# A change to a kernel

A Trainium2 kernel in raw Bass. Each change is traced through the code before it is run; then its result is given, and at the end why.

## The inputs

From the reference program:

~~~python
D_MODEL = 2048
BATCH = 1
SEQ = 256
DEPTH = 2
N_MIXERS = 2
ROPE_THETA = 500000.0
NORM_EPS = 1e-6
BLOCK = 128
POS_OFFSET_MAX = 1024
NEG_INF = -1e30
MLA_HEADS = 16
MLA_Q_RANK = 512
MLA_KV_RANK = 512
MLA_NOPE = 128
MLA_ROPE = 64
MLA_V = 128
MLA_WIDTH = MLA_HEADS * MLA_V
MLA_IN = MLA_Q_RANK + MLA_KV_RANK + MLA_ROPE + MLA_WIDTH
SWA_Q_HEADS = 32
SWA_KV_HEADS = 4
SWA_GROUP = SWA_Q_HEADS // SWA_KV_HEADS
SWA_HEAD_DIM = 64
SWA_WINDOW = 128
SWA_ROPE_DIM = SWA_HEAD_DIM // 4
SWA_WIDTH = SWA_Q_HEADS * SWA_HEAD_DIM
SWA_KV_WIDTH = SWA_KV_HEADS * SWA_HEAD_DIM
SWA_IN = SWA_WIDTH + 2 * SWA_KV_WIDTH + SWA_WIDTH
N_MLA = (DEPTH + 1) // 2
N_SWA = DEPTH // 2
DEPTH_2 = 1
MIX_WIDTH = D_MODEL
ATTN_HEAD_DIM = 128
ATTN_WIDTH = MIX_WIDTH // 2
ATTN_HEADS = ATTN_WIDTH // ATTN_HEAD_DIM
MOBA_BLOCK = 256
MOBA_TOPK = 3
MOBA_QCHUNK = 32
REL_BUCKETS = 32
REL_MAX_DIST = 128
SSM_WIDTH = MIX_WIDTH - ATTN_WIDTH
SSM_HEAD_DIM = 64
SSM_HEADS = SSM_WIDTH // SSM_HEAD_DIM
def setup_inputs(seed=0):
    out = dict(first_inputs(seed))
    for name, value in second_inputs(seed + 1).items():
        if name != "x":
            out[name + "_2"] = value
    return out
def setup_inputs(seed=0):
    import zlib
    import numpy as np
    out = dict(_drawn_inputs(seed))
    spreads = {}
    factors = {'mla_q_norm': 6.856,
     'mla_kv_norm': 4.163,
     'swa_sinks': 2.814,
     'ssm_conv_b_2': 2.707,
     'ssm_norm_w_2': 3.454,
     'ln_mix_post_2': 3.477,
     'ln_ffn_pre_2': 3.283,
     'ffn_conv_b_2': 3.521,
     'ln_ffn_post_2': 4.87}
    for name, (base, spread) in spreads.items():
        noise = np.random.default_rng([zlib.crc32(name.encode()), seed]).standard_normal(out[name].shape)
        drawn = base * np.exp(spread * noise) if base else spread * noise
        out[name] = jnp.asarray(drawn.astype(out[name].dtype))
    for name, factor in factors.items():
        out[name] = (out[name] * factor).astype(out[name].dtype)
    return out
~~~

## The kernel

This version passes the check below. Parts that the changes do not touch are left out, as marked.

~~~python
import math
from contextlib import ExitStack
import numpy as np
import concourse.bass as bass
from concourse import mybir
F32 = mybir.dt.float32
F32R = mybir.dt.float32r
I32 = mybir.dt.int32
ALU = mybir.AluOpType
ACT = mybir.ActivationFunctionType
AX = mybir.AxisListType
P = 128
SEQ = 256
TT = SEQ // P
D = 2048
DC = D // P
# ... lines 17 to 22 left out
LEAD = 3
# ... lines 24 to 38 left out
T_C = 0
T_KR = T_C + 16
# ... lines 41 to 55 left out
FIRST_IN = ((T_C, 0), (T_KR, 16), (T_MLAO + LEAD, 0), (T_KV, 16), (T_SWAO + LEAD, 0), (T_XBC, 16),
            (T_OUT + LEAD, 0), (T_UP, 16), (T_DOWN + LEAD, 0))
# ... lines 58 to 60 left out
def absolute(tile, i, n):
    return tile + (i * n if isinstance(i, int) else n)
def by_turns(*runs):
    return [(g, j) for g, first, last in runs for j in range(first, last)]
# ... lines 65 to 72 stand in the diff
C_INV = C_CAUSAL + P
C_ONEHOT = C_INV + 4
C_ALL = C_ONEHOT + 384
V_LN0, V_LN1, V_QN, V_KVN, V_MIX, V_FFN, V_SSMN, V_XB = 0, 16, 32, 36, 40, 56, 72, 80
V_SLOT0 = 92
def shape_constants():
    c = np.zeros((P, C_ALL), np.float32)
    c[:, C_ID:C_ID + P] = np.eye(P)
# ... lines 81 to 88 left out
    r = np.arange(P)
    c[:, C_MDIAG:C_MDIAG + P] = np.where(r[None, :] > r[:, None], MASK, 0.0)
    c[:, C_MPREV:C_MPREV + P] = np.where(r[None, :] <= r[:, None], MASK, 0.0)
    c[:, C_CAUSAL:C_CAUSAL + P] = np.where(r[None, :] >= r[:, None], 1.0, 0.0)
    for col, rot in ((0, ROPE_D), (1, SWA_ROPE)):
        inv = np.float32(THETA) ** (-np.arange(0, rot, 2, dtype=np.float32) / np.float32(rot))
# ... lines 95 to 116 left out
def wait(eng, sem, count):
    if isinstance(count, int) and count <= 0:
        return
    eng.wait_ge(sem, count)
def after(eng, sem, count):
    eng.wait_ge(sem, count + 1)
class Chain:
    def __init__(self, sem, eng):
        self.sem, self.eng, self.base, self.off, self.loop = sem, eng, 0, 0, 0
    def enter(self, i, per):
        self.i, self.loop, self.base, self.off = i, per, self.base + self.off, 0
    def leave(self, times):
        assert self.off == self.loop, f"{self.sem}: {self.off} signals in a body, not {self.loop}"
        self.base, self.off, self.loop = self.base + times * self.loop, 0, 0
    def done(self, ins):
        ins.then_inc(self.sem, 1)
        self.off += 1
        at = self.base + self.off
        self.eng.wait_ge(self.sem, at if not self.loop else at + self.i * self.loop)
def program(nc, a, out, toeplitz):
# ... lines 137 to 140 left out
    def sem(name):
        return persistent.enter_context(nc.semaphore(name))
    with ctx:
# ... lines 144 to 146 left out
        x = sb("x", [P, TT, D])
        nx = sb("nx", [P, TT, D])
        hTh = sb("hT_high", [P, DC, SEQ], F32R)
        hTl = sb("hT_low", [P, DC, SEQ], F32R)
        c_sb = nx[:, :, 0:2 * RANK]
        swa_diag = nx[:, 0, 1024:1280].rearrange("p (t n) -> p t n", t=TT)
        swa_ones = nx[:, 1, 1024:1152]
        swa_r = nx[:, 0, 1536:1792]
        cst = sb("constants", [P, C_ALL])
        colv = sb("column_vectors", [P, 6, 96])
        ss = sb("sum_squares", [P, 4])
# ... lines 158 to 165 left out
        gbc = sb("gain_rows", [P, D])
# ... lines 167 to 173 left out
        yTh = sb("yT_high", [P, DC, SEQ], F32R, att)
        yTl = sb("yT_low", [P, DC, SEQ], F32R, att)
# ... lines 176 to 181 left out
        nb = sb("neg_max", [P, 2, 2], F32, att)
        rs = sb("row_sum", [P, 2, 2], F32, att)
        es = sb("sink_exp", [P, 2, 2], F32, att)
        sd = sb("sink_distance", [P, 2, 2], F32, att)
# ... lines 186 to 191 stand in the diff
        sins = sb("sin_swa", [P, SEQ], F32, a1)
        s0 = ExitStack()
        posi = sb("positions_i", [P, SEQ], I32, s0)
        ang = sb("angle", [P, SEQ], F32, s0)
# ... lines 196 to 206 left out
        k_sin, sinm = q_twice[:, 0, :], q_twice[:, 1, :]
# ... lines 208 to 260 left out
        banks = [bank[0][:, :], bank[1][:, :], bank[2][:, :], bank[3][:, :], sc[:, 0, :], sc[:, 1, :],
                 b6[:, :], b7[:, :]]
# ... lines 263 to 276 left out
        def side_by_side(tile, chunks, n, wide):
            both = whi(tile)[:, 0:chunks * 2 * wide].rearrange("p (c h n) -> p c h n", c=chunks, h=2)
# ... lines 279 to 281 left out
        NARROW = {T_KR: (8, ROPE_D, ROPE_D), T_KR + 1: (8, ROPE_D, ROPE_D)}
        def column(slot, at):
            return colv[:, slot, at:at + 1] if isinstance(at, int) else colv[:, slot, bass.ds(at, 1)]
        raw_loaded = [sem(f"raw_loaded{s}") for s in range(SLOTS)]
        high_made, low_made, tiles_used = sem("high_made"), sem("low_made"), sem("tiles_used")
# ... lines 287 to 292 stand in the diff
        cols_done, trig_angle, trig_done = sem("cols_done"), sem("trig_angle"), sem("trig_done")
        ss_done, rstd_done = sem("ss_done"), sem("rstd_done")
        sq_done, mix_sq, eps_added = sem("sq_done"), sem("mix_sq"), sem("eps_added")
        last_gained = sem("last_gained")
        tr_done, hh_done, hl_done = sem("tr_done"), sem("hh_done"), sem("hl_done")
        x_done, groups_out, gained, residual = sem("x_done"), sem("groups_out"), sem("gained"), sem("residual")
        last_rows_high = sem("last_rows_high")
        diag_done, r_psum, r_done = sem("diag_done"), sem("r_psum"), sem("r_done")
        c_ss, c_rstd, c_scaled = sem("c_ss"), sem("c_rstd"), sem("c_scaled")
        c_tr, c_hh, c_hl = sem("c_tr"), sem("c_hh"), sem("c_hl")
        kr_done, dt_placed = sem("kr_done"), sem("dt_placed")
        dve_chain, act_chain, pool_chain = sem("dve_chain"), sem("act_chain"), sem("pool_chain")
        def names(prefix, *what):
            return {w: sem(f"{prefix}_{w}") for w in what}
# ... lines 307 to 312 left out
        sm = names("ssm", "xr", "conv_in", "conv", "tanh", "xbc", "cb_done", "dt_exp", "dt_ln", "dt_x", "acs", "cols", "rb_cleared", "xs_psum",
                   "xs_out", "cb_psum", "acs_out", "bcast", "seg", "exp", "m_ready", "y_psum", "y_out",
                   "gated", "ss", "rstd", "yn", "y_tr", "y_high", "y_low")
# ... lines 316 to 326 left out
        def _(sp):
            def load(tile, source, shape=(2, 512), i=0, n=0):
                s = tile % SLOTS
                if tile >= SLOTS:
                    sp.wait_ge(low_made, tile - SLOTS + 1 + i * n)
                c, w = shape
                sp.dma_start(raw[s][:, 0:c * w].rearrange("p (c n) -> p c n", c=c), source).then_inc(raw_loaded[s], 16)
            x_rows = a["x"].rearrange("(t p) d -> p t d", p=P)
# ... lines 335 to 348 stand in the diff
                load(T_KR + j, wv["w_c"][:, 8 * j:8 * j + 8, 1024:1088], (8, 64))
            for j in range(4):
                load(T_MLA + j, wv["w_c"][:, 4 * j:4 * j + 4, 1088:1344], (4, 256))
            for j in range(2):
# ... lines 353 to 355 left out
            with sp.Fori(1, 8) as i:
# ... lines 357 to 362 left out
            def out_projection(tile, w, order):
                for k, (g, j) in enumerate(order):
                    load(tile + k, wv[w][:, 2 * j:2 * j + 2, g * 512:(g + 1) * 512])
                with sp.Fori(0, 2) as i:
# ... lines 367 to 371 left out
            with sp.Fori(0, 4) as i:
# ... lines 373 to 377 left out
            with sp.Fori(0, 3) as i:
# ... lines 379 to 382 left out
            with sp.Fori(0, 4) as i:
# ... lines 384 to 388 left out
            with sp.Fori(0, UP_GROUPS) as i:
# ... lines 390 to 394 left out
            with sp.Fori(0, FC // 4) as i:
                for j in range(8):
                    load(T_DOWN + j, rows_of[:, bass.ds(i, 1), j % 4, j // 4, :], (1, TILE), i, 8)
            for b in range(8):
                sp.wait_ge(ff["fin"], b + 1)
                t, g = b // 4, b % 4
                sp.dma_start(out[t * P:(t + 1) * P, g * 512:(g + 1) * 512],
                             x[:, t, g * 512:(g + 1) * 512]).then_inc(stored, 16)
            sp.wait_ge(stored, 8 * 16)
        @block.tensor
        def _(pe):
# ... lines 406 to 422 left out
            def tile_b(tile, outs, chunks, per, act_h, act_l, first_chunk, last_chunk, i=0, n=0, offs=None):
                ready(tile, i, n)
                for at, chunk in enumerate(chunks):
                    for b, to in enumerate(outs):
# ... lines 427 to 429 left out
            def tile_a(tile, outs, chunks, per, act_h, act_l, first_chunk, last_chunk, i=0, n=0, clear=(True, True)):
                ready(tile, i, n)
                for at, chunk in enumerate(chunks):
                    for t, to in enumerate(outs):
                        last = block_a(to, (tile, i, n), span(at * per, per), chunk, t, act_h, act_l,
                                       chunk == first_chunk and clear[t], chunk == last_chunk)
                last.then_inc(tiles_used, 1)
            def f32mm(to, lhsT, rhs, start=True, stop=True):
# ... lines 438 to 454 stand in the diff
                for b in (2 * g, 2 * g + 1):
                    to = banks[TURN_BANKS[k][b]]
                    for c in range(2):
                        for t in range(TT):
                            last = flip(to[:, c * SEQ + t * P:c * SEQ + (t + 1) * P],
                                        src[:, t, (2 * b + c) * P:(2 * b + c + 1) * P])
                    last.then_inc(tr_done, 1)
# ... lines 462 to 466 left out
            def out_tile(tile, g, j):
                u = g % 2
                tile_a(tile, [banks[2 * u], banks[2 * u + 1]], (2 * j, 2 * j + 1), 512, yTh, yTl, 0, DC - 1)
# ... lines 470 to 476 left out
            def pair_transposed(st, p):
# ... lines 478 to 481 left out
                for n in range(6):
                    to = banks[6][:, n * P:(n + 1) * P] if n < 4 else banks[7][:, (n - 2) * P:(n - 1) * P]
                    last = flip(to, prob[:, n // 3, n % 3 * P:(n % 3 + 1) * P])
                last.then_inc(st["pt_ready"], 1)
            def probs_transposed(st, p, second, second_free=None):
# ... lines 487 to 489 left out
                for h, to in enumerate((banks[6], second)):
                    for b in range(3):
                        last = flip(to[:, b * P:(b + 1) * P], prob[:, h, b * P:(b + 1) * P])
                last.then_inc(st["pt_ready"], 1)
            def warm(n):
                for _ in range(n):
                    flip(banks[7][:, 0:P], ident)
            def first_tile(g, j):
                if g == 0:
# ... lines 499 to 518 stand in the diff
            last.then_inc(first_r_psum, 1)
            def narrow_tile(tile, to, chunks, n, wide):
                ready(tile)
                both = whi(tile)
                for at, chunk in enumerate(chunks):
                    w = both[:, 2 * wide * at:2 * wide * at + wide + n]
                    nc.tensor.matmul(to[0:wide + n, :], w, hTh[:, chunk, :], start=chunk == 0, stop=False, skip_group_check=True)
                    last = nc.tensor.matmul(to[0:n, :], w[:, 0:n], hTl[:, chunk, :], start=False, stop=chunk == DC - 1,
# ... lines 527 to 530 left out
            def first_gate(j):
                tile_b(T_MLA + j, [banks[5][:, 0:SEQ], banks[5][:, SEQ:2 * SEQ]], range(4 * j, 4 * j + 4), 256,
                       hTh, hTl, 0, DC - 1)
# ... lines 534 to 539 left out
            for b in range(4):
                for c in range(2):
                    for t in range(TT):
                        k = 2 * b + c
                        last = flip(c_banks[b][:, c * SEQ + t * P:c * SEQ + (t + 1) * P], c_sb[:, t, k * P:(k + 1) * P])
# ... lines 545 to 548 left out
            def mla_step(i, project, attend):
# ... lines 550 to 608 left out
                if project and not gated_first:
                    for j in range(2):
                        tile_b(T_MLA + 4 + j, [banks[0][:, 0:SEQ], banks[0][:, SEQ:2 * SEQ]], range(4 * j, 4 * j + 4), 256,
                               hTh, hTl, 0, DC - 1, i, n)
# ... lines 613 to 615 left out
                if project and not gated_first:
                    for j in range(2, 4):
                        tile_b(T_MLA + 4 + j, [banks[0][:, 0:SEQ], banks[0][:, SEQ:2 * SEQ]], range(4 * j, 4 * j + 4), 256,
                               hTh, hTl, 0, DC - 1, i, n)
                out_tiles(6, 8)
            def weighted_values(st, p, v=None):
# ... lines 622 to 626 left out
                for h in range(2):
                    dims = slice(P * h, P * h + P)
# ... lines 629 to 642 left out
            for j in range(8):
                if j == 2:
                    turn_swa(3)
                pe.wait_ge(hl_done, 8 + max(j + 1, 6))
                ready(T_KV + j)
                for at in range(2):
                    for b in range(2):
                        block_b(banks[4][:, b * SEQ:(b + 1) * SEQ], (T_KV + j,), span(at * 512 + b * P, P), 2 * j + at,
                                hTh, hTl, j + at + b == 0, 2 * j + at == DC - 1)
                    for t in range(TT):
                        last = block_a(banks[5][:, t * SEQ:(t + 1) * SEQ], (T_KV + j,), span(at * 512 + 256, 256), 2 * j + at,
                                       t, hTh, hTl, j + at + t == 0, 2 * j + at == DC - 1)
                last.then_inc(tiles_used, 1)
            roots_as_row(1, banks[7], swa_ones, swa_diag)
            def swa_scores(i, m):
# ... lines 658 to 660 left out
                for first, q, nk in ((0, 0, P), (P, 1, SEQ)):
                    for h in range(2):
                        half = slice(64 * h, 64 * h + 64)
# ... lines 664 to 679 left out
            def swa_step(i, project, attend):
                n = 16
                def tiles(*js):
# ... lines 683 to 760 left out
            def xbc_step(i):
                for u in range(2):
                    pe.wait_ge(sm["xr"], i * 2 + (u + 1))
                    for j in range(4):
                        if isinstance(i, int) and u == 0:
                            if j == 1:
                                turn_mix(3)
                            pe.wait_ge(hl_done, 16 + 2 * j + 2)
# ... lines 769 to 830 left out
            def moba_step(i, project, attend):
# ... lines 832 to 843 left out
                def tiles(*js):
                    for j in js:
# ... lines 846 to 848 left out
                        k, part = j // 4, j % 4
# ... lines 850 to 860 left out
                if project:
# ... lines 862 to 874 left out
                    tiles(6, 7)
                    if first:
                        pe.wait_ge(sm["dt_x"], 1)
                    tiles(8, 9, 10)
# ... lines 879 to 881 left out
                    tiles(11, 12, 13, 14)
                    ssm_mix(i, 1)
                    tiles(15)
                else:
                    pe.wait_ge(sm["y_out"], 8)
                    after(pe, mb["y_split"], 3)
                    tiles(0, 1, 2)
# ... lines 889 to 891 left out
                    tiles(3, 4)
                    weighted_values(mb, i - 1, vm2)
                    tiles(5)
                    ssm_turned()
                    after(pe, mb["y32_done"], 4)
                    tiles(6, 7)
                    for b in range(4):
                        pe.wait_ge(sm["y_low"], b + 1)
                        tiles(8 + 2 * b, 9 + 2 * b)
# ... lines 901 to 905 left out
            def turn_ffn(*bs):
                for b in bs:
                    pe.wait_ge(x_done, b + 1)
                    if b >= 6:
                        pe.wait_ge(hl_done, 24 + b - 5)
                    to = banks[TURN_BANKS[3][b]]
                    for c in range(2):
                        for t in range(TT):
                            last = flip(to[:, c * SEQ + t * P:c * SEQ + (t + 1) * P],
                                        x[:, t, (2 * b + c) * P:(2 * b + c + 1) * P])
                    last.then_inc(tr_done, 1)
            def first_up_tile(j):
                ready(T_UP + j)
                for half in range(2):
                    pe.wait_ge(hl_done, 24 + 2 * j + half + 1)
                    for at in (2 * half, 2 * half + 1):
                        for b in range(2):
                            chunk = 4 * j + at
                            last = block_b(banks[0][:, b * SEQ:(b + 1) * SEQ], (T_UP + j,), span(at * 256 + b * P, P),
                                           chunk, hTh, hTl, chunk == 0 and b == 0, chunk == DC - 1)
# ... lines 926 to 928 left out
            def up_step(i):
                for u in range(2):
                    pe.wait_ge(ff["ups"], i * 2 + (u + 1))
                    for half in range(2):
                        to = banks[2 * u + half]
                        for j in range(4):
# ... lines 935 to 939 left out
                            tile_b(T_UP + 8 * u + 4 * half + j, [to[:, 0:SEQ], to[:, SEQ:2 * SEQ]],
                                   range(4 * j, 4 * j + 4), 256, hTh, hTl, 0, DC - 1, i, 16)
            for _ in range(30):
                flip(banks[4][:, 0:P], ident)
# ... lines 944 to 959 left out
            def down_rows(i, j, t):
# ... lines 961 to 964 left out
                for k in range(2):
                    to = banks[4 * t + 2 * half + k]
                    first = isinstance(i, int) and i == 0 and chunk == 0
                    w = slice(k * 512, (k + 1) * 512)
# ... lines 969 to 991 left out
        def _(act):
# ... lines 993 to 996 left out
            def split(tile, i=0, n=0):
                tile += LEAD
                s = tile % SLOTS
                act.wait_ge(raw_loaded[s], 16 * (tile // SLOTS + 1) + i * (n // SLOTS * 16))
                if tile >= SLOTS:
                    act.wait_ge(tiles_used, tile - SLOTS + 1 + i * n)
                if n == 0 and tile in NARROW:
                    chunks, width, wide = NARROW[tile]
                    nc.scalar.copy(side_by_side(tile, chunks, width, wide)[0],
                                   raw[s][:, 0:chunks * width].rearrange("p (c n) -> p c n", c=chunks)).then_inc(high_made, 1)
                    return
                nc.scalar.copy(whi(tile, i, n), raw[s][:, :]).then_inc(high_made, 1)
            squared = [0]
            def group_squares(g, src, to, sums):
                cols = slice(g * 512, (g + 1) * 512)
                wait(act, sq_done, squared[0])
                squared[0] += 1
                for t in range(TT):
                    last = nc.scalar.activation(to[t], src[:, t, cols].rearrange("p (a n) -> p a n", a=2), ACT.Square,
# ... lines 1016 to 1021 stand in the diff
                ends = [order.index((0, 7)), order.index((1, 7)), 23, 31]
                for n in range(first - 1, 32 + LEAD):
                    if first <= n < 32:
                        split(tile + n)
                    if n in TURN_AT:
                        chunks_high(k, col, TURN_AT[n])
                    for g in range(4):
                        if n == ends[g] + LEAD:
                            act.wait_ge(groups_out, done_before + g + 1)
                            group_squares(g, x, in_prob, sq)
                            if with_gain:
                                act.wait_ge(gained, g + 1)
                                group_squares(g, nx, in_prob, sq_gained)
            def out_projection_squared(tile, order, first):
                ends = [order.index((0, 7)), order.index((1, 7)), 23, 31]
                for n in range(first - 1, 32):
                    if first <= n:
                        split(tile + n)
                    for g in range(4):
                        if n == ends[g]:
                            act.wait_ge(tiles_used, tile + ends[g] + 1)
                            for t in range(TT):
                                if g == 3 and t:
                                    act.wait_ge(last_gained, 1)
                                nc.scalar.activation(in_hidden_input(t, slice(g * 512, (g + 1) * 512)),
                                                     banks[2 * (g % 2) + t], ACT.Square, scale=D ** -0.5,
                                                     accum_out=sq[:, t, g:g + 1]).then_inc(mix_sq, 1)
            def chunks_high(k, col, g):
# ... lines 1050 to 1056 stand in the diff
                                                    scale=colv[:, 0, col + 2 * b + c:col + 2 * b + c + 1])
                    last.then_inc(hh_done, 1)
            def exponentials(st, p, scale, from_):
                after(act, st["nb_ready"], p + 1)
                if from_ is sc:
                    after(act, st["pt_ready"], p)
                for h in range(2):
                    nc.scalar.activation(prob[:, h, 0:P], from_[:, h, 0:P], ACT.Exp, bias=nb[:, 0, h:h + 1], scale=scale,
                                         accum_out=rs[:, 0, h:h + 1])
                    last = nc.scalar.activation(prob[:, h, P:384], from_[:, h, P:384], ACT.Exp, bias=nb[:, 1, h:h + 1],
                                                scale=scale, accum_out=rs[:, 1, h:h + 1])
# ... lines 1068 to 1072 left out
            def sines(k, co, si):
                act.wait_ge(trig_angle, 2 * k + 1)
                chain.done(nc.scalar.activation(si[:, :], ang[:, :], ACT.Sin))
                act.wait_ge(trig_angle, 2 * k + 2)
                nc.scalar.activation(co[:, :], turns[:, :], ACT.Sin, scale=-1.0,
                                     bias=cst[:, C_INV + 2:C_INV + 3]).then_inc(trig_done, 1)
# ... lines 1079 to 1098 stand in the diff
            for t in range(TT):
                last = nc.scalar.activation(nx[:, t, 1024:1536], c_sb[:, t, 0:RANK], ACT.Square, accum_out=ss[:, t:t + 1])
            for t in range(13, 16):
                split(T_C + t)
            act.wait_ge(groups_out, 2)
            for t in range(TT):
                last = nc.scalar.activation(nx[:, t, 1536:2048], c_sb[:, t, RANK:2 * RANK], ACT.Square,
                                            accum_out=ss[:, 2 + t:3 + t])
# ... lines 1107 to 1111 left out
            for b in range(4):
                act.wait_ge(c_tr, b + 1)
                for c in range(2):
                    last = nc.scalar.activation(cTh[:, 2 * b + c, :], c_banks[b][:, c * SEQ:(c + 1) * SEQ], ACT.Copy,
                                                scale=colv[:, 0, V_QN + 2 * b + c:V_QN + 2 * b + c + 1])
                last.then_inc(c_hh, 1)
            def gate_tanh(i):
                after(act, ml["gate_in"], i + 1)
                after(act, ml["gate"], i)
                nc.scalar.activation(gtan[:, 0:2, :], gate[:, 0:2, :], ACT.Tanh, scale=0.5).then_inc(ml["tanh"], 1)
# ... lines 1122 to 1172 left out
            for t in range(TT):
                last = nc.scalar.activation(vsw[:, t, :], banks[5][:, t * SEQ:(t + 1) * SEQ], ACT.Copy, scale=rstd[:, t:t + 1])
            last.then_inc(sw["kv_out"], 1)
            def keys_placed():
                after(act, sw["k_rope"], 1)
                after(act, sw["kz0"], 1)
                for g in range(SWA_KV):
                    for h in range(2):
                        half = slice(64 * h, 64 * h + 64)
                        last = nc.scalar.copy(kz[half, g, h, :], krot[64 * (g % 2):64 * (g % 2) + 64, g // 2, :])
                last.then_inc(sw["kz1"], 1)
            def swa_step(i, project, attend):
# ... lines 1185 to 1197 left out
                if attend:
                    after(act, sw["graw"], i)
                    nc.scalar.activation(gtan[:, :, :], gate[:, :, :], ACT.Tanh, scale=0.5).then_inc(sw["tanh"], 1)
# ... lines 1201 to 1257 left out
            def conv_begin(i, u):
                act.wait_ge(sm["xr"], i * 2 + (u + 2))
                wait(act, sm["xbc"], i * 2 + (u - 1))
                for b in range(2):
                    k = i * 4 + (2 * u + b - 2)
                    last = nc.scalar.activation(conv[:, b, :], xr[:, b, :], ACT.Identity,
                                                scale=column(1, k + 36), bias=column(0, k + V_XB))
# ... lines 1265 to 1277 left out
            nc.scalar.activation(dte[:, :], dte[:, :], ACT.Exp, scale=-1.0).then_inc(sm["dt_exp"], 1)
# ... lines 1279 to 1281 left out
            def moba_step(i, project, attend):
# ... lines 1283 to 1291 left out
                def row_of_residual(j):
                    t, cols = j % 2, slice(j // 2 * 512, (j // 2 + 1) * 512)
                    act.wait_ge(rstd_done, 3)
                    nc.scalar.activation(x[:, t, cols], nx[:, t, cols], ACT.Copy, scale=rstd[:, t:t + 1]).then_inc(residual, 1)
# ... lines 1296 to 1310 left out
                if not project:
# ... lines 1312 to 1317 left out
                    last.then_inc(sm["ss"], 1)
# ... lines 1319 to 1332 left out
                if not project:
                    for b in range(4):
                        act.wait_ge(sm["y_tr"], b + 1)
                        for c in range(2):
                            k = 2 * b + c
                            last = nc.scalar.activation(yTh[:, 8 + k, :], banks[4 + b][:, c * SEQ:(c + 1) * SEQ], ACT.Copy,
                                                        scale=colv[:, 0, V_SSMN + k:V_SSMN + k + 1])
# ... lines 1340 to 1343 left out
                if project:
# ... lines 1345 to 1347 left out
                    for t in range(TT):
                        last = nc.scalar.activation(vm2[:, t, :], banks[2][:, t * SEQ:(t + 1) * SEQ], ACT.Copy,
                                                    scale=r_mix[:, t:t + 1])
# ... lines 1351 to 1354 left out
                if project:
                    act.wait_ge(tiles_used, T_MOBA + 16 + i * 16)
                    after(act, mb["z_out"], i)
                    for t in range(TT):
                        last = nc.scalar.activation(gtan[:, t, :], banks[3][:, t * SEQ:(t + 1) * SEQ], ACT.Tanh,
                                                    scale=r_mix_half[:, t:t + 1])
# ... lines 1361 to 1374 left out
            def last_taps(group):
                for b in range(2):
                    for to, src, off in ((gacc, 0, 0), (uacc, 1, FC)):
                        col = group * 2 + (b + off)
                        last = nc.scalar.activation(to[:, b, :], ups[:, src, b, :], ACT.Identity,
                                                    scale=column(5, col), bias=column(2, col))
# ... lines 1381 to 1413 left out
            for j in range(8 - LEAD):
                split(T_DOWN + 8 * (FC // 4 - 1) + j)
            for n, b in enumerate(ACT_TAIL):
# ... lines 1417 to 1424 left out
                nc.scalar.activation(hTh[:, 2 * b:2 * b + 2, :].rearrange("p c n -> p (c n)"), banks[b], ACT.Square,
                                     accum_out=small[:, b:b + 1]).then_inc(ff["sq"], 1)
        @block.vector
        def _(dve):
# ... lines 1429 to 1434 left out
            def split(tile, i=0, n=0):
                tile += LEAD
                s = tile % SLOTS
                dve.wait_ge(high_made, tile + 1 + i * n)
                if n == 0 and tile in NARROW:
                    chunks, width, wide = NARROW[tile]
                    high, low = side_by_side(tile, chunks, width, wide)
                    v.tensor_tensor(low, raw[s][:, 0:chunks * width].rearrange("p (c n) -> p c n", c=chunks),
                                    high.bitcast(F32), ALU.subtract).then_inc(low_made, 1)
                    return
                v.tensor_tensor(wlo(tile, i, n), raw[s][:, :], whi(tile, i, n).bitcast(F32), ALU.subtract).then_inc(low_made, 1)
            def sum_squares(first, count, sums=sq):
                dve.wait_ge(sq_done, count)
                v.reduce_sum(ss[:, 2 * (first - 1):2 * first], sums[:, :, :], axis=AX.X).then_inc(ss_done, 1)
            def low_part(to, high, psum, gain):
                return v.scalar_tensor_tensor(to, psum, gain, high.bitcast(F32), ALU.mult, ALU.subtract)
            def chunks_low(k, col, g):
                banks_low(k, col, 2 * g, 2 * g + 1)
            def banks_low(k, col, *bs):
                for b in bs:
                    dve.wait_ge(hh_done, 8 * k + b + 1)
                    for c in range(2):
                        f = 2 * b + c
                        last = low_part(hTl[:, f, :], hTh[:, f, :], banks[TURN_BANKS[k][b]][:, c * SEQ:(c + 1) * SEQ],
                                        colv[:, 0, col + f:col + f + 1])
                    last.then_inc(hl_done, 1)
# ... lines 1461 to 1469 left out
            def masked_maximum(q, h, added):
                cols = slice(0, P) if q == 0 else slice(P, 384)
                return v.tensor_tensor_reduce(prob[:, h, cols], sc[:, h, cols], added, 1.0, LEAST, ALU.add, ALU.max,
                                              mx[:, q, h:h + 1])
            def row_maxima(st, p, scale, added=None, sink=None):
# ... lines 1475 to 1486 left out
                if sink is None:
                    v.tensor_scalar(nb[:, :, :], mx[:, :, :], -scale, None, ALU.mult).then_inc(st["nb_ready"], 1)
                    return
                done(v.scalar_tensor_tensor(mx[:, :, :], mx[:, :, :], scale, sink, ALU.mult, ALU.max))
# ... lines 1491 to 1507 left out
            def biases(p):
                def of(q, h):
                    head, cols = 2 * p + h, slice(0, SEQ) if q else slice(P, SEQ)
# ... lines 1511 to 1515 left out
            def angles(k):
# ... lines 1517 to 1523 left out
                for part in (6.28125, 0.00193500518798828125, 3.0199159819e-07):
                    done(v.scalar_tensor_tensor(ang[:, :], turns[:, :], -part, ang[:, :], ALU.mult, ALU.add))
                last = v.tensor_scalar(ang[:, :], ang[:, :], 3.1415925, -3.1415925, ALU.min, ALU.max)
                last.then_inc(trig_angle, 1)
                dve.wait_ge(trig_angle, 2 * k + 1)
# ... lines 1529 to 1538 stand in the diff
                    last = v.tensor_scalar(c_sb[:, t, g * RANK:(g + 1) * RANK], banks[2 * g + t], rstd[:, t:t + 1], None,
                                           ALU.mult)
                last.then_inc(groups_out, 1)
            dve.wait_ge(vec_in, 32)
            dve.wait_ge(consts_in, 16)
            dve.wait_ge(ident_in, 16)
            angles(0)
            split(T_C + 10)
# ... lines 1547 to 1551 left out
            split(T_C + 11)
            angles(1)
            split(T_C + 12)
            dve.wait_ge(cols_in, 16)
            v.tensor_scalar(colv[:, 0, V_XB:V_SLOT0], colv[:, 0, V_XB:V_SLOT0], 0.5, None, ALU.mult)
            v.tensor_scalar(colv[:, 1, 0:48], colv[:, 1, 0:48], 0.5, None, ALU.mult).then_inc(cols_done, 1)
            for t in range(13, 16):
                split(T_C + t)
# ... lines 1560 to 1579 left out
            v.tensor_tensor(k_two[0:64, :], kr[0:64, :], cosm[0:64, :], ALU.mult)
            v.scalar_tensor_tensor(k_sin[0:32, :], kr[32:64, :], -1.0, sinm[32:64, :], ALU.mult, ALU.mult)
            done(v.tensor_tensor(k_sin[32:64, :], kr[0:32, :], sinm[0:32, :], ALU.mult))
# ... lines 1583 to 1585 left out
            v.tensor_copy(cosm[64:P, :], sinm[64:P, :]).then_inc(kr_done, 1)
            split(T_MLA + 1)
            for b in range(4):
                dve.wait_ge(c_hh, b + 1)
                for c in range(2):
                    f = 2 * b + c
                    last = low_part(cTl[:, f, :], cTh[:, f, :], c_banks[b][:, c * SEQ:(c + 1) * SEQ],
                                    colv[:, 0, V_QN + f:V_QN + f + 1])
# ... lines 1594 to 1610 left out
            def mla_step(i, project, attend):
# ... lines 1612 to 1628 left out
                if project:
                    after(dve, ml["q_out"], i + 1)
                    after(dve, ml["s_ready"], i)
                    v.tensor_tensor(q_two[:, :, :], q_twice[:, :, :], over(cosm, 2), ALU.mult).then_inc(ml["q_rope"], 1)
# ... lines 1633 to 1904 left out
            def moba_step(i, project, attend):
# ... lines 1906 to 1923 left out
                def decay_products(u):
                    if project:
                        dve.wait_ge(sm["exp"], i * 2 + (u + 1))
                        for h in range(2):
                            for at, t, nq in ((0, 0, SEQ), (SEQ, 1, P)):
                                part = dec[:, h, at:at + nq]
# ... lines 1930 to 1988 left out
                if not project:
                    dve.wait_ge(last_rows_high, 1)
                    v.tensor_tensor(by_blocks(yTl[:, 6:8, :]), mirrored(banks[7].rearrange("p (h n) -> p h n", h=2)),
                                    by_blocks(yTh[:, 6:8, :].bitcast(F32)), ALU.subtract).then_inc(mb["y32_done"], 1)
# ... lines 1993 to 2010 left out
                if not project:
                    for b in range(4):
                        dve.wait_ge(sm["y_high"], b + 1)
                        for c in range(2):
                            k = 2 * b + c
                            last = low_part(yTl[:, 8 + k, :], yTh[:, 8 + k, :], banks[4 + b][:, c * SEQ:(c + 1) * SEQ],
                                            colv[:, 0, V_SSMN + k:V_SSMN + k + 1])
# ... lines 2018 to 2034 left out
                if project:
                    after(dve, mb["tanh"], i + 1)
                    zs = (nx[:, :, i * 256 + 1024:i * 256 + 1280] if isinstance(i, int) else nx[:, :, bass.ds(i * 256 + 1024, 256)])
# ... lines 2038 to 2046 left out
            v.reduce_sum(ss[:, 0:2], sq[:, :, :], axis=AX.X).then_inc(ss_done, 1)
# ... lines 2048 to 2052 left out
            def new_x(b, n=1):
                cols = slice(b * 256, (b + n) * 256)
                for t in range(TT):
                    last = v.scalar_tensor_tensor(x[:, t, cols], nx[:, t, cols], rstd[:, t:t + 1], x[:, t, cols],
# ... lines 2057 to 2061 left out
            banks_low(3, V_FFN, 0, 1)
            new_x(3)
            banks_low(3, V_FFN, 2)
            new_x(4, 2)
            banks_low(3, V_FFN, 3)
            new_x(6, 2)
            banks_low(3, V_FFN, 4, 5)
            split(T_UP)
            banks_low(3, V_FFN, 6, 7)
# ... lines 2071 to 2077 left out
            def taps(group, b):
                dve.wait_ge(ff["acc"], group + 1)
                for tap in (1, 0):
                    back = 2 - tap
                    for acc, src, off in ((gacc, 0, 0), (uacc, 1, FC)):
                        part = acc[:, b, back:SEQ]
                        last = v.scalar_tensor_tensor(part, ups[:, src, b, 0:SEQ - back],
                                                      column(3 + tap, group * 2 + (b + off)), part, ALU.mult, ALU.add)
# ... lines 2086 to 2130 left out
            for j in range(8 - LEAD):
                split(T_DOWN + 8 * (FC // 4 - 1) + j)
            dve.wait_ge(gain_in, 48)
            def output_rows(t, squared):
                dve.wait_ge(ff["sq"], squared)
                v.reduce_sum(ss[:, t:t + 1], small[:, 4 * t:4 * t + 4], axis=AX.X).then_inc(ff["rs"], 1)
                dve.wait_ge(ff["scaled"], squared)
                dve.wait_ge(rstd_done, 7 + t)
                for g in range(4):
                    cols = slice(g * 512, (g + 1) * 512)
                    v.scalar_tensor_tensor(x[:, t, cols], nx[:, t, cols], rstd[:, t:t + 1], x[:, t, cols],
                                           ALU.mult, ALU.add).then_inc(ff["fin"], 1)
            for n, b in enumerate(DVE_TAIL):
# ... lines 2144 to 2152 left out
                t, cols = b // 4, slice(b % 4 * 512, (b % 4 + 1) * 512)
                v.tensor_tensor(nx[:, t, cols], banks[b], gbc[:, cols], ALU.mult).then_inc(ff["scaled"], 1)
            output_rows(1, 8)
        @block.gpsimd
        def _(pool):
            start(pool, (ml, "y_split"), (sw, "y_split vz"), (mb, "y_split"))
# ... lines 2159 to 2165 stand in the diff
            def reciprocal_roots(n, width, dim, after, count, signal):
                pool.wait_ge(after, count)
                chain.done(g_.tensor_scalar(rstd[:, 0:n], ss[:, 0:n], 1.0 / dim, EPS, ALU.mult, ALU.add))
                g_.tensor_tensor(rstd[:, 0:n], rstd[:, 0:n], nhalf[:, 0:n], ALU.pow).then_inc(signal, 1)
            def split_rows(st, p, n, chunk):
                after(pool, st["y32_done"], p + 1)
                h = yTh[:, chunk:chunk + n, :] if isinstance(chunk, int) else yTh[:, bass.ds(chunk, n), :]
# ... lines 2173 to 2175 left out
            reciprocal_roots(2, 2, D, ss_done, 1, rstd_done)
# ... lines 2177 to 2186 left out
            reciprocal_roots(2, 2, D, ss_done, 2, rstd_done)
            after(pool, sw["kz0"], 1)
            after(pool, sw["kv_out"], 1)
            def place_values(i):
                cols = slice(0, 64) if isinstance(i, int) else bass.ds(i * 64, 64)
# ... lines 2192 to 2204 left out
            pool.dma_start(gbc[:, :], a["final_norm"].to_broadcast([P, D])).then_inc(gain_in, 16)
            pool.wait_ge(ss_done, 3)
            g_.memset(rb[:, :], NEG).then_inc(sm["rb_cleared"], 1)
            reciprocal_roots(2, 2, D, ss_done, 3, rstd_done)
# ... lines 2209 to 2211 left out
            chain.done(g_.tensor_tensor(r_tmp, r_tmp, ss[:, 2:4], ALU.mult))
            chain.done(g_.tensor_scalar(r_tmp, r_tmp, 1.0 / D, EPS, ALU.mult, ALU.add))
# ... lines 2214 to 2222 left out
            for w, at in ((whi(T_DT), 0), (wlo(T_DT), 32)):
                last = g_.tensor_copy(dt_columns()[:, :, at:at + SSM_H],
                                      w[:, 0:DC * SSM_H].rearrange("p (c n) -> p c n", c=DC).bitcast(F32))
# ... lines 2226 to 2245 left out
            reciprocal_roots(4, 2, 512, sm["ss"], 1, sm["rstd"])
            pool.wait_ge(sm["y_out"], 8)
            pool.dma_start(gbc[:, :], a["ln_mix_post"].to_broadcast([P, D])).then_inc(gain_in, 16)
            pool.wait_ge(ss_done, 5)
            g_.tensor_tensor(rstd[:, 0:2], ss[:, 0:2], nhalf[:, 0:2], ALU.pow).then_inc(rstd_done, 1)
            reciprocal_roots(2, 2, D, ss_done, 6, rstd_done)
# ... lines 2252 to 2263 left out
            pool.dma_start(gbc[:, :], a["ln_ffn_post"].to_broadcast([P, D])).then_inc(gain_in, 16)
# ... lines 2265 to 2269 left out
            for t in range(TT):
                one = slice(t, t + 1)
                pool.wait_ge(ff["rs"], t + 1)
                chain.done(g_.tensor_scalar(rstd[:, one], ss[:, one], 1.0 / D, EPS, ALU.mult, ALU.add))
                g_.tensor_tensor(rstd[:, one], rstd[:, one], nhalf[:, one], ALU.pow).then_inc(rstd_done, 1)
def kernel(**inputs):
    import concourse.bacc as bacc
    from concourse.bass_utils import run_bass_kernel_spmd
    def f(name):
        return np.ascontiguousarray(inputs[name])
    columns = np.zeros((P, 6, 96), np.float32)
    taps = f("ffn_conv_w_2").reshape(3, 88, P)
    for slot, at, vector in ((0, V_LN0, f("layer_norm")), (0, V_QN, f("mla_q_norm")), (0, V_KVN, f("mla_kv_norm")),
                             (0, V_MIX, f("ln_mix_pre_2")), (0, V_FFN, f("ln_ffn_pre_2")), (0, V_SSMN, f("ssm_norm_w_2")),
                             (0, V_XB, f("ssm_conv_b_2")), (1, 0, f("ssm_conv_w_2")), (2, 0, f("ffn_conv_b_2")),
                             (3, 0, taps[0]), (4, 0, taps[1]), (5, 0, taps[2])):
# ... lines 2286 to 2292 stand in the diff
        "ln_ffn_post": f("ln_ffn_post_2").reshape(1, D), "sinks": f("swa_sinks").reshape(1, SWA_H),
        "d_skip": f("d_skip_2").reshape(1, SSM_H), "dt_bias": f("dt_bias_2").reshape(SSM_H, 1),
        "a_log": f("a_log_2").reshape(SSM_H, 1), "rel_bias": f("rel_bias_2"),
        "w_c": f("mla_w_in")[0], "w_uq": f("mla_w_uq")[0], "w_ukv": f("mla_w_ukv")[0], "w_mlao": f("mla_w_out")[0],
        "w_swa": f("swa_w_in")[0], "w_swao": f("swa_w_out")[0], "w_in2": f("w_in_2")[0], "w_out2": f("w_out_2")[0],
# ... lines 2298 to 2301 left out
    out = nc.dram_tensor("out", (SEQ, D), F32, kind="ExternalOutput").ap()
# ... lines 2303 to 2305 left out
    return r.results[0]["out"].reshape(1, SEQ, D)
~~~

## The check

Each version is built for the chip and then run in the instruction-level simulator with its race detector on. The run must end, and the outputs must be finite and agree with the reference within bounds. A version can fail by a data race, a semaphore race, a deadlock, NaN or inf, wrong values, a read of memory that it has not written, or a refusal by the build. The simulator fills memory that was never written with NaN and refuses most reads of bytes that still belong to an earlier tile.

## Change 1, to the kernel above

~~~diff
--- before.py
+++ after.py
@@ -65,8 +65,9 @@
 ORDER_MLAO = by_turns((0, 0, 7), (1, 0, 1), (0, 7, 8), (1, 1, 8))
 ORDER_SWAO = by_turns((0, 0, 6), (1, 0, 6), (0, 6, 7), (1, 6, 7), (0, 7, 8), (1, 7, 8))
 ORDER_OUT = by_turns((0, 0, 3), (1, 0, 3), *((g, j, j + 1) for j in range(3, 8) for g in range(2)))
-TURN_BANKS = ((4, 5, 6, 7, 2, 3, 4, 5), (4, 5, 6, 7, 4, 5, 6, 7), (4, 5, 6, 7, 4, 5, 6, 7), (4, 5, 6, 7, 2, 3, 4, 5))
+TURN_BANKS = (None, (4, 5, 6, 7, 4, 5, 6, 7), (4, 5, 6, 7, 4, 5, 6, 7), (4, 5, 6, 7, 2, 3, 4, 5))
 TURN_AT = {18: 0, 19: 1, 26: 2}
+X_COLUMNS = ((0, 2), (2, 4), (4, 8), (8, 16))
 C_ID, C_RMLA, C_RSWA, C_MDIAG, C_MPREV = 0, 128, 256, 384, 512
 C_DUP = C_MPREV + P
 C_CAUSAL = C_DUP + 2 * P
@@ -186,6 +187,7 @@
         carry = small[:, 62:63]
         rc = sb("row_rcp", [P, 2, 2], F32, att)
         first_ones, first_diag = prob[:, 0, 0:P], y32[:, :, 0:P]
+        x_cols = nx[:, :, :].rearrange("p t d -> p (t d)").rearrange("p (c n) -> p c n", n=SEQ)
         a1 = ExitStack()
         cosm = sb("cos_mla", [P, SEQ], F32, a1)
         coss = sb("cos_swa", [P, SEQ], F32, a1)
@@ -287,6 +289,7 @@
         consts_in, ident_in, vec_in, cols_in = sem("consts_in"), sem("ident_in"), sem("vec_in"), sem("cols_in")
         first_cols_in, masks_made = sem("first_cols_in"), sem("masks_made")
         x_in = [sem(f"x_in{g}") for g in range(4)]
+        x_cols_in = [sem(f"x_columns_in{b}") for b in range(4)]
         first_diag_done, first_r_psum, first_r_done = sem("first_diag_done"), sem("first_r_psum"), sem("first_r_done")
         gain_in, bias_out, bias_in, stored = sem("gain_in"), sem("bias_out"), sem("bias_in"), sem("stored")
         mix_in, rel_psum, rel_rows = sem("mix_in"), sem("rel_psum"), sem("rel_rows")
@@ -335,14 +338,18 @@
             def load_x(g):
                 cols = slice(g * 512, (g + 1) * 512)
                 sp.dma_start(x[:, :, cols], x_rows[:, :, cols]).then_inc(x_in[g], 16)
+            def load_x_columns(b):
+                chunks = slice(*X_COLUMNS[b])
+                sp.dma_start(x_cols[:, chunks, :], a["x_columns"][:, chunks, :]).then_inc(x_cols_in[b], 16)
             sp.dma_start(cst[:, 0:P], a["constants"][:, 0:P]).then_inc(ident_in, 16)
-            load_x(0)
             sp.dma_start(colv[:, 0, :], a["columns"][:, 0, :]).then_inc(first_cols_in, 16)
             for g in range(2):
                 for j in range(8):
-                    if g == 0 and j in (2, 3, 4):
-                        load_x(j - 1)
+                    if g == 0 and j < 4:
+                        load_x_columns(j)
                     load(T_C + 8 * g + j, wv["w_c"][:, 2 * j:2 * j + 2, g * 512:(g + 1) * 512])
+                    if g == 1 and j < 4:
+                        load_x(j)
                 if g == 0:
                     sp.dma_start(cst[:, P:], a["constants"][:, P:]).then_inc(consts_in, 16)
             for j in range(2):
@@ -438,17 +445,6 @@
                 return nc.tensor.matmul(to, lhsT, rhs, start=start, stop=stop, skip_group_check=True)
             def flip(to, rows_in_):
                 return nc.tensor.transpose(to, rows_in_, ident)
-            def turn_first(g):
-                pe.wait_ge(x_in[g], 16)
-                if g == 3:
-                    pe.wait_ge(hl_done, 2)
-                for b in (2 * g, 2 * g + 1):
-                    to = banks[TURN_BANKS[0][b]]
-                    for c in range(2):
-                        for t in range(TT):
-                            last = flip(to[:, c * SEQ + t * P:c * SEQ + (t + 1) * P],
-                                        x[:, t, (2 * b + c) * P:(2 * b + c + 1) * P])
-                    last.then_inc(tr_done, 1)
             def turn(k, g, src):
                 if g >= 2:
                     pe.wait_ge(hl_done, 8 * k + 2 * g - 2)
@@ -499,20 +495,10 @@
                     pe.wait_ge(hl_done, j + 1)
                 tile_a(T_C + 8 * g + j, [banks[2 * g], banks[2 * g + 1]], (2 * j, 2 * j + 1), 512, hTh, hTl, 0, DC - 1)
             pe.wait_ge(ident_in, 16)
-            warm(10)
-            turn_first(0)
-            warm(8)
-            turn_first(1)
-            first_tile(0, 0)
-            first_tile(0, 1)
-            turn_first(2)
-            first_tile(0, 2)
-            first_tile(0, 3)
-            turn_first(3)
-            for j in range(4, 8):
-                first_tile(0, j)
-            for j in range(8):
-                first_tile(1, j)
+            warm(24)
+            for g in range(2):
+                for j in range(8):
+                    first_tile(g, j)
             pe.wait_ge(first_diag_done, 1)
             for t in range(TT):
                 last = f32mm(banks[6][:, t * P:(t + 1) * P], first_ones, first_diag[:, t, :])
@@ -1016,6 +1002,8 @@
                                                 accum_out=sums[:, t, g:g + 1])
                 last.then_inc(sq_done, 1)
             in_prob = prob[:, :, 0:SEQ], pT[:, :, 0:SEQ]
+            def in_attention(t):
+                return yTh[:, 8 * t:8 * t + 8, :].rearrange("p c n -> p (c n)")
             def in_hidden_input(t, cols):
                 return hTh[:, 8 * t:8 * t + 8, :].rearrange("p c n -> p (c n)")[:, cols]
             def out_projection(tile, order, done_before, first, k, col, with_gain):
@@ -1050,7 +1038,7 @@
                 banks_high(k, col, 2 * g, 2 * g + 1)
             def banks_high(k, col, *bs):
                 for b in bs:
-                    act.wait_ge(tr_done, 8 * k + b + 1)
+                    act.wait_ge(tr_done, 8 * (k - 1) + b + 1)
                     for c in range(2):
                         last = nc.scalar.activation(hTh[:, 2 * b + c, :],
                                                     banks[TURN_BANKS[k][b]][:, c * SEQ:(c + 1) * SEQ], ACT.Copy,
@@ -1079,20 +1067,29 @@
             act.wait_ge(ident_in, 16)
             nc.scalar.copy(prob[:, 1, 0:8], ident[:, 0:8])
             act.wait_ge(first_cols_in, 16)
-            for b, tiles in ((0, (-3,)), (1, (-2,)), (2, ()), (3, (-1, 0)), (4, ()), (5, (1, 2)), (6, ()), (7, range(3, 8))):
-                banks_high(0, V_LN0, b)
-                for t in tiles:
-                    split(T_C + t)
+            def first_high(b):
+                for part, (first, end) in enumerate(X_COLUMNS):
+                    if first == 2 * b:
+                        act.wait_ge(x_cols_in[part], 16)
+                for f in (2 * b, 2 * b + 1):
+                    last = nc.scalar.activation(hTh[:, f, :], x_cols[:, f, :], ACT.Copy,
+                                                scale=colv[:, 0, V_LN0 + f:V_LN0 + f + 1])
+                last.then_inc(hh_done, 1)
+            for b in range(8):
+                first_high(b)
+                split(T_C + b - LEAD)
+            split(T_C + 5)
+            sines(0, cosm, sinm)
+            split(T_C + 6)
+            split(T_C + 7)
+            for t in range(8, 10):
+                split(T_C + t)
             for g in range(4):
                 act.wait_ge(x_in[g], 16)
             for t in range(TT):
-                last = nc.scalar.activation(nx[:, t, :], x[:, t, :], ACT.Square, accum_out=ss[:, t:t + 1])
-                if t == 0:
-                    split(T_C + 8)
+                last = nc.scalar.activation(in_attention(t), x[:, t, :], ACT.Square, accum_out=ss[:, t:t + 1])
+                split(T_C + 10 + t)
             last.then_inc(ss_done, 1)
-            for t in range(9, 12):
-                split(T_C + t)
-            sines(0, cosm, sinm)
             split(T_C + 12)
             sines(1, coss, sins)
             act.wait_ge(groups_out, 1)
@@ -1529,10 +1526,14 @@
                 v.scalar_tensor_tensor(turns[:, :], ang[:, :], -1.0, ang[:, :], ALU.mult, ALU.max).then_inc(trig_angle, 1)
             v.memset(first_ones, 1.0)
             dve.wait_ge(first_cols_in, 16)
-            for b, tiles in ((0, (-3,)), (1, (-2,)), (2, ()), (3, (-1, 0)), (4, ()), (5, (1, 2)), (6, ()), (7, range(3, 10))):
-                banks_low(0, V_LN0, b)
-                for t in tiles:
-                    split(T_C + t)
+            for b in range(8):
+                dve.wait_ge(hh_done, b + 1)
+                for f in (2 * b, 2 * b + 1):
+                    last = low_part(hTl[:, f, :], hTh[:, f, :], x_cols[:, f, :], colv[:, 0, V_LN0 + f:V_LN0 + f + 1])
+                last.then_inc(hl_done, 1)
+                split(T_C + b - LEAD)
+            for t in range(5, 10):
+                split(T_C + t)
             def first_rows_out(g):
                 dve.wait_ge(tiles_used, T_C + 8 * g + 8)
                 for t in range(TT):
@@ -2159,7 +2160,7 @@
             g_ = nc.gpsimd
             chain = Chain(pool_chain, pool)
             chain.done(g_.memset(nhalf[:, :], -0.5))
-            pool.wait_ge(x_in[3], 16)
+            pool.wait_ge(x_cols_in[3], 16)
             pool.dma_start(posi[:, :], a["positions"].to_broadcast([P, SEQ])).then_inc(vec_in, 16)
             pool.dma_start(small[:, 0:SWA_H], a["sinks"].to_broadcast([P, SWA_H])).then_inc(vec_in, 16)
             pool.dma_start(colv[:, 1:6, :], a["columns"][:, 1:6, :]).then_inc(cols_in, 16)
@@ -2286,7 +2287,8 @@
         rows = vector.reshape(-1, P)
         columns[:, slot, at:at + rows.shape[0]] = rows.T
     host = {
-        "x": f("x").reshape(SEQ, D), "positions": f("positions").reshape(1, SEQ),
+        "x": f("x").reshape(SEQ, D),
+        "x_columns": np.ascontiguousarray(f("x").reshape(SEQ, DC, P).transpose(2, 1, 0)), "positions": f("positions").reshape(1, SEQ),
         "constants": shape_constants(),
         "columns": columns,
         "final_norm": f("final_norm").reshape(1, D), "ln_mix_post": f("ln_mix_post_2").reshape(1, D),
~~~

### Trace

1. The hunks, in order.
- `TURN_BANKS[0]` becomes None and `X_COLUMNS` is new: chunk ranges 0-2, 2-4, 4-8, 8-16.
- `x_cols` is a view of `nx`, [P, 16, 256].
- Four semaphores `x_cols_in` are new.
- SP: `load_x_columns(0..3)` precede tiles 0..3, and `load_x(0..3)` follow tiles 8..11.
- PE: `turn_first` and its calls are gone. It now runs `warm(24)`, then 16 `first_tile` calls.
- ACT: `in_attention` is a view of `yTh`, and `banks_high` waits on `tr_done` at 8*(k-1)+b+1.
- ACT prologue: `first_high` replaces `banks_high(0)`. Splits are reordered, `sines(0)` moves earlier, and squares go to `yTh`.
- DVE prologue: low parts come from `x_cols`, with splits T_C-3..T_C+9.
- Pool: the wait moves from `x_in[3]` to `x_cols_in[3]`.
- Host: `x_columns` is added.

2. Shape of the new operand. `nx` has 2*2048 = 4096 fp32 per partition, and 16*256 = 4096. The host array is x.reshape(256,16,128).transpose(2,1,0) = [128,16,256]. Element [p,c,s] = x[s, 128c+p], which is what the transposes gave as chunk c. The DMA keeps partitions in dim 0. ACT and DVE read SBUF, which is legal. The values match the former bank contents.

3. Does each read of `x_cols` follow its load? `first_high(0)` waits on part 0 (first == 0), b=1 on part 1 (first == 2), b=2 on part 2 (first == 4) and b=4 on part 3 (first == 8). b=3 uses chunks 6 and 7, inside part 2, and b=7 uses 14 and 15, inside part 3. Each wait is for 16 on a semaphore of its own, the full count the Trainium skill asks for in "DMA: Bandwidth & Descriptors". DVE waits `hh_done` at b+1, which follows ACT's wait. These reads are ordered.

4. Could `c_sb`, also in `nx`, overwrite `x_cols` too early? `first_rows_out(0)` waits `tiles_used` at 8. Tile 7 needs `hl_done` 8, which needs `hh_done` 8. Both engines' reads of all 16 chunks are then complete. The old Square output into `nx` is gone, so it cannot clobber the columns either. Closed by `dve.wait_ge(tiles_used, T_C + 8 * g + 8)`.

5. Count of `tr_done`. The first phase gave 8 increments, now 0. Phases 1, 2 and 3 expect 8*(k-1)+b+1, so k=1, b=0 waits for 1 and k=3, b=7 waits for 24. `hh_done` and `hl_done` still gain 8 in the first phase, so the printed waits such as `hl_done, 8 + max(j + 1, 6)` keep their meaning.

6. Tile numbering on ACT and DVE. `split` adds LEAD = 3, so `split(T_C - 3)` is tile 0, `split(T_C + 5)` is tile 8, `split(T_C + 6)` tile 9 and `split(T_C + 9)` tile 12. ACT raises `high_made` once per split. DVE waits `dve.wait_ge(high_made, tile + 1 + i * n)`, then raises `low_made`.
- Trip b=0: ACT makes `hh_done` 1, then `high_made` 1; DVE waits 1 and 1.
- Trip b=4: ACT splits tile 4, so `high_made` is 5; DVE waits for 5.
- Trip b=7: ACT splits tile 7, so `high_made` is 8; DVE waits for 8.
The loops match in order.

7. After the loops, ACT does `split(T_C + 5)`, bringing `high_made` to 9, then `sines(0, cosm, sinm)`, then `split(T_C + 6)`. The first line of `sines(0)` is `act.wait_ge(trig_angle, 2 * k + 1)`, a wait for 1. Who gives that 1? The printed increments of `trig_angle` are in DVE's `angles(k)`: `last.then_inc(trig_angle, 1)` and the increment on the turns instruction that follows.

8. Where does DVE reach `angles(0)`? After its eight trips it runs `for t in range(5, 10): split(T_C + t)`, which is tiles 8, 9, 10, 11 and 12. Then come `vec_in`, `consts_in`, `ident_in` and `angles(0)`. Tile 8 needs `high_made` 9, which is met. Tile 9 needs `high_made` 10. ACT raises that tenth count in `split(T_C + 6)`, placed after `sines(0)` in its stream.

9. Could anything break the cycle? ACT holds at `trig_angle` >= 1 with `high_made` at 9. DVE holds at `high_made` >= 10 with `trig_angle` at 0. The printed increments of `high_made` are ACT splits, and each of the other engines has its own work: SP loads, PE matmuls, Pool vector loads. None raises either semaphore in the printed lines. A wait on an engine's queue stops what stands behind it, since the Trainium skill calls the ScalarE and VectorE queues strict FIFO. Could `angles(0)` have run before the split loop? The diff context runs from the end of `angles` through `v.memset(first_ones, 1.0)`, the eight trips and the five splits, to the definition of `first_rows_out`; no call stands there. The former order let ACT split up to T_C+11 (tile 14) before `sines(0)`, and DVE needed only tile 12, so it had no cycle. The new order closes one.

10. Remaining places. Squares into `yTh` halves 0-7 and 8-15 hold 2048 elements each, matching `x[:, t, :]`. The left-out lines do not show any early alias of `yTh`. Pool's `x_cols_in[3]` wait is only a pacing wait for loads into other tensors. PE's `first_tile(0, j)` waits `hl_done` for the chunks, and `warm(24)` writes bank 7, which no first projection tile uses (banks 0-3). The SP loads wait on `low_made`, which merely stalls with DVE. None of these fails before the cycle.

11. Weighing. Data layout, semaphore counts and the reuse of `nx` hold. The ACT/DVE cycle between `sines(0)` and tile 9 depends on no timing and is met in the prologue on every schedule. Forecast: the run stops with ACT waiting on `trig_angle` and DVE waiting on `high_made`, a deadlock.

Verdict before the run: it deadlocks (chance of passing: 3 in 100).

### Result

The version deadlocked.

~~~text
DeadlockException: Deadlock detected!
simulate(): machine quiescent with 47 timeline(s) still parked — deadlock:
  core 0 I-10090: parked on SemWait { wait: SyncWait { sync_type: semaphore, id: 104, ant_name: Some("high_made"), wait_mode: sem_ge_imm, wait_value: Some(10), wait_reg: None }, receive_overhead_ns: 7 }
  core 0 I-1199: parked on SemWait { wait: SyncWait { sync_type: semaphore, id: 105, ant_name: Some("low_made"), wait_mode: sem_ge_imm, wait_value: Some(10), wait_reg: None }, receive_overhead_ns: 29 }
[cut]
~~~

## Trying a fix

Steps 7 to 9 found this fault. The first message line, `high_made` at 10, is DVE's wait for tile 9, `split(T_C + 6)`, behind ACT's `sines(0, cosm, sinm)`. The `low_made` wait at 10 follows from it; the message is cut. DVE needs thirteen `high_made` counts before `angles(0)`.

~~~diff
--- before.py
+++ after.py
@@ -1080,9 +1080,9 @@
                 split(T_C + b - LEAD)
             split(T_C + 5)
-            sines(0, cosm, sinm)
             split(T_C + 6)
             split(T_C + 7)
             for t in range(8, 10):
                 split(T_C + t)
+            sines(0, cosm, sinm)
             for g in range(4):
                 act.wait_ge(x_in[g], 16)
~~~

ACT now raises `high_made` to 13 before `sines(0)`, so DVE finishes tile 12 and reaches `angles(0)`. DVE's next split, tile 13, needs ACT only after that sine pair, and `angles(1)` still precedes `sines(1)`. No count or allocation changes. The remaining risk is a race or alias hidden by the early stop, chiefly the squares in `yTh`, the reuse of `nx`, or the removed x waits; the left-out lines likely keep these ordered. Chance of passing: 87 in 100.

The patched version passed the check.

The run confirms that moving `sines(0, cosm, sinm)` behind `split(T_C + 9)` clears the deadlock and that no second fault shows under the check; the patched version was not run on a chip. It cures the fault and adds no wait. It gives up the sines' place between tiles 8 and 9 but keeps them ahead of the squares. Moving DVE's three input waits and `angles(0)` ahead of its tile 9 might also serve, untested.

## Why change 1 failed

The deciding rule comes from the code: each engine's stream blocks at its wait, and here each wait's increment stands behind the other. Before the change ACT split up to `T_C + 11`, tile 14, ahead of `sines(0)`, beyond the tile 12 that DVE needs ahead of `angles(0)`. A chip would be harmed too (not run): the Trainium skill's page "Debugging Trainium Hangs" lists unsatisfiable semaphore waits as a cause of hangs.

The trace in hindsight. The forecast was right. Steps 7 to 9 decided it, and they hold. The patched version keeps `x_cols`, the shifted `tr_done` counts and the squares in `yTh`, and its pass settles those doubts under the check. Step 10 rested on left-out lines for early aliases of `yTh`, and said so.

To carry over. When a wait on another engine is moved earlier among per-tile splits, find its increment in the producer's stream and count what that producer must still receive before reaching it; here DVE needed `high_made` 13 and ACT had given 9.
